# A change to a kernel

A Trainium2 kernel in Tile. Each change is traced through the code before it is run; then its result is given, and at the end why.

## The inputs

From the reference program:

~~~python
D_MODEL = 1024
BATCH = 1
SEQ = 256
DEPTH = 1
LA_HEADS = 4
LA_DK = 128
LA_DV = 128
LA_QK = LA_HEADS * LA_DK
LA_V = LA_HEADS * LA_DV
CONV_K = 4
CHUNK = 64
DIFF_HEADS = 4
DIFF_DH = 64
DIFF_DV = 2 * DIFF_DH
DIFF_QK = DIFF_HEADS * 2 * DIFF_DH
DIFF_V = DIFF_HEADS * DIFF_DV
Q_BLOCK = 128
NUM_BUCKETS = 32
MAX_DISTANCE = 128
D_MIX = LA_V + DIFF_V
SPLIT_SIZES = [3 * LA_QK if False else 2 * LA_QK + LA_V, LA_V, LA_HEADS, LA_HEADS, DIFF_QK, DIFF_QK, DIFF_V]
SPLIT_IDX = [int(s) for s in np.cumsum(SPLIT_SIZES)[:-1]]
IN_DIM = int(sum(SPLIT_SIZES))
LA_CONV_DIM = 2 * LA_QK + LA_V
D_FF = -(-(8 * D_MODEL // 3) // 256) * 256
NORM_EPS = 1e-6
GLA_HEADS = 4
GLA_DK = 64
GLA_DV = 128
GLA_LOWRANK = 16
GLA_TAU = 16.0
GLA_CHUNK = 64
MOBA_HEADS = 8
MOBA_DH = 64
MOBA_BLOCK = 256
MOBA_TOPK = 3
MOBA_QCHUNK = 128
REL_BUCKETS = 32
REL_MAX_DIST = 128
MEM_LEN = 256
MEM_HEADS = 4
MEM_DH = 128
N_GROUPS = 4
EXPERTS_PER_GROUP = 8
N_EXPERTS = N_GROUPS * EXPERTS_PER_GROUP
def setup_inputs(seed=0):
    out = dict(first_inputs(seed))
    for name, value in second_inputs(seed + 1).items():
        if name != "x":
            out[name + "_2"] = value
    return out
def setup_inputs(seed=0):
    import zlib
    import numpy as np
    out = dict(_drawn_inputs(seed))
    spreads = {}
    factors = {'lambda_q2': 2.771,
     'lambda_k2': 6.929,
     'g_mem_2': 7.671,
     'g_mix_2': 2.674,
     'g_gla_head_2': 3.499,
     'g_cross_2': 6.492,
     'b_router_group_2': 21.424,
     'b_router_expert_2': 57.512,
     'g_final_2': 8.049,
     'g_moe_2': 8.0}
    for name, (base, spread) in spreads.items():
        noise = np.random.default_rng([zlib.crc32(name.encode()), seed]).standard_normal(out[name].shape)
        drawn = base * np.exp(spread * noise) if base else spread * noise
        out[name] = __import__('jax').numpy.asarray(drawn.astype(out[name].dtype))
    for name, factor in factors.items():
        out[name] = (out[name] * factor).astype(out[name].dtype)
    return out
~~~

## The kernel

This version passes the check below. Parts that the changes do not touch are left out, as marked.

~~~python
import math
from contextlib import ExitStack
import numpy as np
import concourse.bass as bass
import concourse.tile as tile
from concourse import mybir
import concourse._compat as _compat
def _quiet(msg, *args, **kwargs):
    pass
_compat.warn_once_per_call_stack = _quiet
_compat.log.warn_once_per_call_stack = _quiet
F32 = mybir.dt.float32
# ... lines 13 to 19 left out
T, D = 256, 1024
NEG = -1.0e30
DFF = 2816
NE, DE = 32, 512
# ... lines 24 to 47 left out
    same = (s // 64) == (c // 64)
# ... lines 49 to 64 left out
def onehot_strip():
    bk = t5_buckets()
    oh = np.zeros((33, 384), np.float32)
    for n in range(384):
        rel = min(n - 127, 255)
        oh[bk[rel] if rel >= 0 else 32, n] = 1.0 if rel >= 0 else NEG
    return oh
def colmajor(v):
    v = np.asarray(v)
    return v.reshape(-1, 128).T
def pack_small(I):
    g = lambda n: np.asarray(I[n])
    P = Pack()
    P.add("attn_norm", colmajor(g("attn_norm_w")[0]))
    P.add("ffn_norm", colmajor(g("ffn_norm_w")[0]))
    P.add("g_mix", colmajor(g("g_mix_2")[0]))
    P.add("g_cross", colmajor(g("g_cross_2")[0]))
    P.add("g_moe", colmajor(g("g_moe_2")[0]))
    P.add("g_mem", colmajor(g("g_mem_2")))
    P.add("conv", g("conv_w")[0].reshape(4, 12, 128).transpose(2, 1, 0))
    P.add("la_norm", g("la_norm_w")[0].reshape(128, 1))
    P.add("diff_norm", g("diff_norm_w")[0].reshape(128, 1))
    P.add("gla_norm", g("g_gla_head_2")[0].T)
    P.add("lam_q", np.stack([g("lambda_q1")[0], g("lambda_q2")[0]], 1))
    P.add("lam_k", np.stack([g("lambda_k1")[0], g("lambda_k2")[0]], 1))
    P.add("a_log", np.broadcast_to(g("a_log")[0], (128, 4)))
    P.add("dt_bias", np.broadcast_to(g("dt_bias")[0], (128, 4)))
    ba = np.zeros((1024, 8), np.float32)
    ba[:] = g("w_in")[0][:, 2048:2056]
    P.add("w_ba", ba.reshape(8, 128, 8).transpose(1, 0, 2))
    P.add("w_alr", g("w_in_2")[0][:, 1536:1552].reshape(8, 128, 16).transpose(1, 0, 2))
    P.add("w_alpha", np.concatenate([g("w_alpha_up_2")[0], g("b_alpha_2")[0][None]], 0))
    rb = np.concatenate([g("rel_bias"), g("rel_bias_2")], 1)
    P.add("rel_bias", np.concatenate([rb, np.ones((1, 12), np.float32)], 0))
    wr = np.concatenate([g("w_router_group_2")[0], g("w_router_expert_2")[0]], 1)
    P.add("w_rt", wr.reshape(8, 128, 36).transpose(1, 0, 2))
    P.add("b_rt", np.broadcast_to(np.concatenate([g("b_router_group_2")[0], g("b_router_expert_2")[0]]), (128, 36)))
    P.add("final_norm", colmajor(g("final_norm_w")))
    return P
RD = D ** -0.5
MEM = ((0, 1), (2,), (3,))
ORDER = ("k", "q", "v", "z", "dq", "dk", "dv")
TABLE = {AF.Exp: 0, AF.Ln: 1, AF.Silu: 2, AF.Sigmoid: 3}
TICK = 3413.0
WARM = 0.0
NS1 = 178
NWARM = 18
NKEEP = 5
NAFT = 1
NC1 = 128 + CAP
# ... lines 115 to 124 stand in the diff
           ("vector", "gpsimd"): 155, ("scalar", "gpsimd"): 170, ("gpsimd", "gpsimd"): 95}
    def __init__(self):
        self.free = dict.fromkeys(("tensor", "vector", "scalar", "gpsimd", "sync"), 0.0)
        self.dma, self.step = 0.0, 0.0
        self.tick, self.full, self.cols, self.recent = 0, False, 0.0, []
        self.table = None
        self.wr, self.rd = {}, {}
    def cost(self, eng, op, out, ins):
        n = 1
        for s in out.shape[1:]:
            n *= s
        if eng == "tensor":
            if op == "transpose":
                return max(56, 0.85 * n)
            m = ins[0].shape[-1]
            if ins[0].dtype == F32R:
                return max(109, 0.4225 * n)
            if m == 64:
                return max(80, n) if ins[0].shape[0] == 64 else max(110, 0.95 * n)
            return max(110 if m < 64 else 214, 1.68 * n)
        if n == 1 or op == "tensor_reduce":
            n = 1
            for s in ins[0].shape[1:] if ins else ():
                n *= s
        if eng == "scalar":
            return 0.714 * n + 150
        if eng == "vector":
            return n / 0.96 + (130 if any(i.space == PSUM for i in ins) else 65)
        return 0.84 * n + 36 if op == "memset" else 2.1 * n + 150
    def clock(self, t, c, n):
        k = int((t + c) / TICK)
        if k > self.tick:
            self.full = k == self.tick + 1 and self.cols >= 3300
            self.tick, self.cols = k, 0.0
        self.cols += n
        self.recent = [(a, b) for a, b in self.recent if a > t - TICK] + [(t, n)]
        return c if self.full else 2 * c
    def warm(self):
        t = self.free["tensor"]
        return sum(b for a, b in self.recent if a > t - TICK) >= WARM
    def at(self, ap, eng):
        t, e = self.wr.get(ap.tensor.name, (0.0, eng))
        return t + self.LAT.get((e, eng), 60 if e != eng else 0)
    def note(self, eng, op, args, kw):
        isap = lambda v: hasattr(v, "tensor") and hasattr(v, "ap")
        out = args[0]
        ins = [a for a in (*args[1:], *kw.values()) if isap(a)]
        t = self.free[eng]
        if op == "activation" and args[2] in TABLE and TABLE[args[2]] != self.table:
            t += 1283
# ... lines 175 to 223 left out
class Stream:
    def __init__(self, K, plan):
# ... lines 226 to 235 left out
        self.after = lambda: None
        self.raw = [K.raw.tile([128, 2048], F32, name=f"wr{i}") for i in range(RAW)]
        self.hl = [[K.hl.tile([128, 1024], F32R, name=f"w{c}{i}") for c in "hl"] for i in range(HLB)]
    def load(self, upto=RAW):
        while self.loaded < len(self.units) and self.loaded < self.freed + upto:
            src, k, n = self.units[self.loaded]
            w = self.raw[self.loaded % RAW].rearrange("p (k n) -> p k n", n=n)
# ... lines 243 to 248 left out
    def split(self):
        name, u, k0, kk, n, last = self.pieces[self.nsplit]
        hi, lo = self.hl[self.nsplit % HLB]
        self.K.split(self.raw[u % RAW][:, k0 * n:(k0 + kk) * n], hi, lo)
# ... lines 253 to 256 left out
    def pump(self):
        m = self.K.m
        now = m.free["tensor"]
        while self.nsplit < min(self.used + HLB - 1, len(self.pieces)):
            u = self.pieces[self.nsplit][1]
            if u >= self.loaded or m.wr[self.raw[u % RAW].tensor.name][0] > max(now, m.free["vector"]):
# ... lines 263 to 266 left out
    def when(self):
        m = self.K.m
        i = self.used
        if i < self.nsplit:
            return m.at(self.hl[i % HLB][1], "tensor")
        u = self.pieces[i][1]
        return max(m.wr[self.raw[u % RAW].tensor.name][0] if u < self.loaded else 0.0, m.free["vector"]) + 2300
    def next(self, name):
# ... lines 275 to 279 left out
        _, _, _, kk, n, _ = self.pieces[i]
        hi, lo = (w.rearrange("p (k n) -> p k n", n=n) for w in self.hl[i % HLB])
        return hi, lo, kk
class Experts:
    def __init__(self, K, pool):
        self.K, self.slots, self.units, self.n, self.early = K, [], {}, 0, True
# ... lines 286 to 290 left out
        self.more(pool, range(NRE))
# ... lines 292 to 294 left out
    def fetch(self, slot, e, q, cut=False):
        nc, I = self.K.nc, self.K.I
# ... lines 297 to 309 left out
    def load(self, upto):
# ... lines 311 to 314 left out
        if self.n == len(self.order) - 2 and upto >= len(self.order):
# ... lines 316 to 319 left out
            for i, (w, _) in enumerate(two):
# ... lines 321 to 324 left out
class Trans:
    def __init__(self, K, pool, n, name, now=True):
        self.pool, self.n, self.name, self.h = pool, n, name, None
        self.half, self.scale, self.r, self.rb = [], [], None, None
        if now:
            self.make()
    def make(self):
        if self.h is None:
            self.h, self.l = ([self.pool.tile([128, 2, T], F32R, name=self.name + c, tag="g") for _ in range(self.n // 2)]
                              for c in "hl")
    def need(self, k):
        if self.half and k % 4 == 0:
            yield self.half[k // 4]
    def rbc(self, n=2):
        return self.rb[:, None, :].to_broadcast([128, n, T])
    def hi(self, k):
        return self.h[k // 2][:, k % 2]
    def lo(self, k):
        return self.l[k // 2][:, k % 2]
class K:
    def __init__(self, tc, nc, I, out, coff, soff, taps=None):
        self.tc, self.I, self.out = tc, I, out
# ... lines 347 to 387 left out
        while not all(c.done for c in until):
# ... lines 389 to 402 left out
    def take(self, n=1):
        while len(self.freeb) < n:
            yield (n,)
        b = [self.freeb.pop(0) for _ in range(n)]
# ... lines 407 to 468 left out
        ps = [taken[:2], taken[2:]]
        for half in range(2):
            if half:
                for d in second:
                    yield d
            for n in range(2):
                k = 4 * half
                while k < 4 * half + 4:
                    yield self.S.when()
                    hi, lo, kk = self.S.next(name)
                    for t in range(2):
                        for k1 in range(kk):
                            self.rows(ps[n][t], x, k + k1, t, hi[:, k1], lo[:, k1], k + k1 == 0, k + k1 == 7)
                            yield 0
                        if k + kk == 8:
                            self.residual(ps[n][t], t, n, ss)
                    k += kk
                if half:
                    self.give(*ps[n])
                    self.finish(done[n])
    def finish(self, c):
        c.done, c.ready = True, self.m.step
    def residual(self, ps, t, n, ss):
        nc = self.nc
        xs = self.x[t][:, n * 512:(n + 1) * 512]
        nc.vector.tensor_tensor(xs, ps, xs, op=ALU.add)
        nc.scalar.activation(self.junk, xs, AF.Square, scale=RD, accum_out=ss[:, t, n:n + 1])
    def to_sb(self, x, dst, scale=1.0):
        nc = self.nc
        def f(i, b):
            o = dst[i]
            if len(b.shape) == 2:
                if len(o.shape) == 3:
                    o = o.rearrange("p a b -> p (a b)")
                nc.scalar.activation(o, b, AF.Copy, scale=x.r[:, i:i + 1])
            elif scale == 1.0:
                nc.vector.tensor_tensor(o, b, x.rbc(), op=ALU.mult)
            else:
                nc.vector.scalar_tensor_tensor(o, b, scale, x.rbc(), op0=ALU.mult, op1=ALU.mult)
        return f
    def rsqrt(self, out, in_, scale, eps):
        nc = self.nc
        nc.vector.tensor_scalar(out, in_, scale, eps, op0=ALU.mult, op1=ALU.add)
        nc.gpsimd.tensor_tensor(out, out, self.mhalf[:, :out.shape[1]], op=ALU.pow)
    def split(self, src, hi, lo):
        self.nc.scalar.activation(hi, src, AF.Copy)
        self.nc.vector.tensor_tensor(lo, src, hi.bitcast(F32), op=ALU.subtract)
    def const(self, name):
        o, n = self.coff[name]
        return self.cst[0][:, o:o + n] if o < NC1 else self.cst[1][:, o - NC1:o - NC1 + n]
    def small(self, name):
        o, n = self.soff[name]
        return self.sml[0][:, o:o + n] if o < NS1 else self.sml[1][:, o - NS1:o - NS1 + n]
    def row_bc(self, v, name):
        w = [self.g1([128, 512], name) for _ in range(2)]
        for n in range(2):
            self.nc.gpsimd.dma_start(w[n], bass.AP(tensor=v.tensor, offset=v.offset + n * 512, ap=[[0, 128], [1, 512]]))
        return w
    def g1(self, shape, name, dt=F32):
        return self.G1.tile(shape, dt, name=name, tag="g")
    def g2(self, shape, name, dt=F32):
        return self.G2.tile(shape, dt, name=name, tag="g")
    def sums(self):
        return self.sm.tile([128, 2, 2], F32, name="nss", tag="nss", bufs=8)
    def squares(self, x, ss, bank):
        nc = self.nc
        for n in range(2):
            for t in range(2):
                xs = x[t][:, n * 512:(n + 1) * 512]
                if t == 0 or n:
                    nc.scalar.activation(self.junk, xs, AF.Square, scale=RD, accum_out=ss[:, t, n:n + 1])
                else:
                    nc.vector.scalar_tensor_tensor(bank, xs, 1.0 / D, xs, op0=ALU.mult, op1=ALU.mult,
                                                   accum_out=ss[:, t, n:n + 1])
    def inv_rms(self, ss, t=slice(0, 2)):
        r = self.sm.tile([128, 2], F32, name="nr", tag="nr", bufs=8)[:, t]
        self.nc.vector.scalar_tensor_tensor(r, ss[:, t, 0], 1e-6, ss[:, t, 1], op0=ALU.add, op1=ALU.add)
        self.nc.gpsimd.tensor_tensor(r, r, self.mhalf[:, t], op=ALU.pow)
        return r
    def norm_chains(self, x, g, out, done, scale):
        out.half = [Chain(self.norm_half(x, n, g, out, done[n])) for n in range(2)]
        out.scale = [Chain(self.spread(out, scale))]
        return [scale, *out.half, *out.scale]
    def norm_half(self, x, n, g, out, after):
        nc = self.nc
        yield after
        out.make()
        for k in (4 * n, 4 * n + 2):
            bank = yield from self.take()
            b = bank.rearrange("p (k n) -> p k n", k=2)
            for kk in range(2):
                for t in range(2):
                    nc.tensor.transpose(b[:, kk, t * 128:(t + 1) * 128], x[t][:, (k + kk) * 128:(k + kk + 1) * 128], self.ident)
            yield
            self.gained(b, g, out, k)
            self.give(bank)
            yield 0
    def gained(self, b, g, out, k):
        gk = [g[:, k + kk:k + kk + 1] for kk in range(2)]
        for kk in range(2):
            self.nc.scalar.activation(out.hi(k + kk), b[:, kk], AF.Copy, scale=gk[kk])
        for kk in range(2):
            self.nc.vector.scalar_tensor_tensor(out.lo(k + kk), b[:, kk], gk[kk], out.hi(k + kk).bitcast(F32),
                                                op0=ALU.mult, op1=ALU.subtract)
    def rms(self, ss, out, after):
        for d in after:
            yield d
        out.r = self.inv_rms(ss)
        yield out.r
    def spread(self, out, scale):
        yield scale
# ... lines 580 to 586 stand in the diff
        out.rb = rb
    def log1pexp(self, out, x, t1, t2, t3):
        nc = self.nc
        nc.vector.scalar_tensor_tensor(t1, x, -1.0, x, op0=ALU.mult, op1=ALU.min)
        yield t1
        nc.scalar.activation(t2, t1, AF.Exp)
        yield t2
        nc.vector.tensor_scalar(t1, t2, 1.0, None, op0=ALU.add)
        nc.vector.scalar_tensor_tensor(t2, t1, 1.0, t2, op0=ALU.subtract, op1=ALU.subtract)
        yield t1
        nc.scalar.activation(out, t1, AF.Ln)
        nc.scalar.activation(t3, out, AF.Exp, scale=-1.0)
        yield t3
        nc.vector.tensor_tensor(t2, t2, t3, op=ALU.mult)
        nc.vector.tensor_tensor(out, out, t2, op=ALU.subtract)
    def plan(self):
        I = self.I
        w1, w2 = I["w_in"][0], I["w_in_2"][0]
        wo, wo2, wco = I["w_out"][0], I["w_out_2"][0], I["w_co_2"][0]
        wgu, wd = I["w_gate_up"][0], I["w_down"][0]
        wkv, pg, pm = I["w_ckv_2"][0], I["w_proj_gla_2"][0], I["w_proj_moba_2"][0]
        cols = lambda w, c0, nk=8: [(w[k * 128:(k + 4) * 128, c0:c0 + 512], 4, 512) for k in range(0, nk, 4)]
        rows = lambda w, k0, k1: [(w[k * 128:(k + 2) * 128, :], 2, 1024) for k in range(k0, k1, 2)]
        outp = lambda w: [(w[h * 512:h * 512 + 512, n * 512:(n + 1) * 512], 4, 512) for h in range(2) for n in range(2)]
        mem = lambda i: [("mem", [(wkv[:, j * 256:(j + 1) * 256], 8, 256)]) for j in MEM[i]]
        start = dict(k=512, q=0, v=1024, z=1536, dq=2056, dk=2568, dv=3080)
        p = [*((n, cols(w1, start[n])) for n in ORDER),
             *mem(0), ("o1", outp(wo)), *mem(1)]
        nf = DFF // 256
        down = lambda f: ("f", [(wd[f * 256:(f + 1) * 256, :], 2, 1024)])
        for f in range(nf):
            p.append(("f", [(wgu[:, c:c + 256], 8, 256) for c in (f * 256, DFF + f * 256)]))
            if f:
                p.append(down(f - 1))
        p += [down(nf - 1), *mem(2), ("gqk", cols(w2, 0)), ("gv", cols(w2, 512)), ("gr", cols(w2, 1024)),
              ("qm", cols(w2, 1552)), ("km", cols(w2, 2064)), ("vm", cols(w2, 2576))]
        for h in range(2):
            p += [("zg", cols(w2, 3088 + h * 512)), ("zm", cols(w2, 4112 + h * 512))]
        for h in range(2):
            p += [("pg", cols(pg, h * 512, 4)), ("pm", cols(pm, h * 512, 4))]
        wcq = I["w_cq_2"][0]
        p += [("o2", outp(wo2))] + [("cq", [(wcq[:, c:c + 256], 8, 256)]) for c in (0, 256)] + [("o3", rows(wco, 0, 4))]
        return p
    def build(self):
        tc = self.tc
        with ExitStack() as top:
            P = lambda name, bufs, **kw: top.enter_context(tc.tile_pool(name=name, bufs=bufs, **kw))
            self.c = P("cst", 1)
            psum = P("psum", 1, space=PSUM)
            self.dram = P("dram", 1, space=DRAM)
            self.sm = P("sm", 2)
            top.enter_context(tc.manual_schedule())
            self.banks = [psum.tile([128, 512], F32, name=f"bank{i}") for i in range(8)]
            self.freeb, self.turn = list(self.banks), 0
# ... lines 641 to 646 stand in the diff
            self.raw = Q("raw", 1)
            with tc.tile_pool(name="g2a", bufs=NG2A, side="right") as self.G2:
                self.begin()
                self.block1_attn()
            self.experts = Experts(self, P("early", 1, side="right", reuse_waits="tile"))
            with tc.tile_pool(name="g2", bufs=NG2, side="right", reuse_waits="tile") as self.G2:
                self.S.after = lambda: self.experts.load(min(self.experts.n + NAFT, NRE))
                self.block1_ffn()
                out = self.mixer()
            self.rt = P("rt", 1, side="right", reuse_waits="tile")
            self.experts.more(P("rawt", 1, side="right", reuse_waits="tile"), range(NRT))
            self.S.after = lambda: self.experts.load(self.experts.n + NAFT)
            self.S.after()
            self.drive(self.norm_, [out])
            self.mem_attn()
            prj.close()
            A = P("moe", 1, side="left", reuse_waits="tile")
# ... lines 664 to 670 stand in the diff
        nc, I = self.nc, self.I
        self.mhalf = self.c.tile([128, 8], F32, name="mhalf")
        nc.gpsimd.memset(self.mhalf, -0.5)
        self.ones = self.c2.tile([128, 128], F32, name="ones")
        nc.gpsimd.memset(self.ones, 1.0)
        self.x = x = [self.c.tile([128, D], F32, name=f"x{t}") for t in range(2)]
        for t, q in enumerate((nc.sync, nc.scalar)):
            q.dma_start(x[t], I["x"][0, t * 128:(t + 1) * 128, :])
        self.cst = [self.c.tile([128, NC1], F32, name="cst1"),
                    self.c2.tile([128, I["consts"].shape[1] - NC1], F32, name="cst2")]
        self.sml = [self.c2.tile([128, NS1], F32, name="sml1"),
                    self.c2.tile([128, I["small"].shape[1] - NS1], F32, name="sml2")]
        nc.sync.dma_start(self.cst[0], I["consts"][:, :NC1])
        nc.sync.dma_start(self.sml[0], I["small"][:, :NS1])
        self.junk = self.c2.tile([128, 512], F32, name="junk")
        self.cut = self.c2.tile([128, 232], F32, name="cut")
        self.S = Stream(self, self.plan())
        self.S.load(2)
        nc.sync.dma_start(self.sml[1], I["small"][:, NS1:])
        nc.sync.dma_start(self.cst[1], I["consts"][:, NC1:])
        self.S.load()
        self.ident = self.const("ident")
        for _ in range(NWARM):
            self.mm(self.banks[0][:, :128], self.ones, self.ones, True, True)
    def bias_strip(self, after):
        nc = self.nc
        oh = self.g2([33, 384], "oneh")
        nc.sync.dma_start(oh, self.I["onehot"])
        yield after
        b = yield from self.take()
        self.mm(b[:12, :384], self.small("rel_bias")[:33], oh, True, True)
        s = self.g2([12, 384], "bts")
        nc.scalar.activation(s, b[:12, :384], AF.Copy)
        self.give(b)
        self.btd = self.dram.tile([12, 384], F32, name="btd", tag="btd")
        nc.gpsimd.dma_start(self.btd, s)
    def load_bias(self, h0):
        dst = self.g2([128, 2, 256], "btab")
        a = self.btd[h0:h0 + 2, :]
        self.nc.gpsimd.dma_start(dst, bass.AP(tensor=a.tensor, offset=a.offset, ap=[[1, 128], [384, 2], [1, 256]]))
        return dst
    def scores(self, s, q, k):
        self.mm(s[:, 0:128], q[:, 0:128], k[:, 128:256], True, True)
        self.mm(s[:, 128:384], q[:, 128:256], k, True, True)
    def softmax(self, s, bias):
        nc = self.nc
        parts = ((0, 128), (128, 384))
        zs, nms = [], []
        for s_, b in zip(s, bias):
            nm = self.sm.tile([128, 2], F32, name="smm", tag="smm", bufs=8)
            z = self.g2([128, 384], "smz")
# ... lines 722 to 724 left out
            zs.append(z)
            nms.append(nm)
        out = []
        for z, nm in zip(zs, nms):
            rs = self.sm.tile([128, 2], F32, name="sme", tag="sme", bufs=8)
            p = self.g2([128, 384], "smp")
# ... lines 731 to 736 left out
    def probs_T(self, p):
# ... lines 738 to 741 left out
        pT = self.g2([128, 3, 128], "pT")
# ... lines 743 to 773 left out
        for hi, lo, src, sc in part:
            nc.scalar.activation(hi, src, AF.Copy, scale=sc)
        for hi, lo, src, sc in part:
            nc.vector.scalar_tensor_tensor(lo, src, sc, hi.bitcast(F32), op0=ALU.mult, op1=ALU.subtract)
        self.give(bank)
    def conv_silu(self, raw, which):
        nc = self.nc
        conv = self.small("conv").rearrange("p (c i) -> p c i", i=4)
        ys = {}
        for h in range(5):
            if h < 4:
                src = raw[h // 2][:, h % 2]
                cw = conv[:, which * 4 + h]
                y = ys[h] = self.cv.tile([128, T], F32, name="cy", tag="cy")
                nc.scalar.activation(y, src, AF.Copy, scale=cw[:, 3:4])
                for i in range(3):
                    d = 3 - i
                    nc.vector.scalar_tensor_tensor(y[:, d:], src[:, :T - d], cw[:, i:i + 1], y[:, d:],
                                                   op0=ALU.mult, op1=ALU.add)
            if h == 0:
                continue
            yield ys[h - 1]
            yv = ys[h - 1].rearrange("p (t n) -> p t n", t=2)
            if which == 2:
                nc.scalar.activation(self.vT[(h - 1) // 2][:, (h - 1) % 2], yv, AF.Silu)
                continue
            dst = self.kq[h - 1][:, :, 1 - which]
            nc.scalar.activation(dst, yv, AF.Silu)
            sq = self.cv.tile([128, 2, 128], F32, name="lsq", tag="lsq", bufs=2)
            nc.gpsimd.tensor_tensor(sq, dst, dst, op=ALU.mult)
            self.sqs.append((which, h - 1, sq))
            if h % 2 == 0:
                yield sq
                self.sumsq()
    def sumsq(self):
        while self.sqs:
            which, h, sq = self.sqs.pop(0)
            for t in range(2):
                col = (which * 2 + t) * 4 + h
                self.mm(self.ssp[:, col:col + 1], sq[:, t], self.ones[:, 0:1], True, True)
    def block1_attn(self):
        with self.tc.tile_pool(name="cv", bufs=2, side="right") as self.cv:
            self.block1_attn_()
        for t in range(2):
            self.tap(f"xa{t}", self.x[t])
    def block1_attn_(self):
        nc = self.nc
        ss = self.sums()
        xT = Trans(self, self.XT, 8, "xT")
        self.squares(self.x, ss, self.banks[7])
        n0 = self.norm_chains(self.x, self.small("attn_norm"), xT, [self.m.wr[self.x[1].tensor.name][0]] * 2,
# ... lines 825 to 832 stand in the diff
            v=lambda: self.job_ws("v", xT, 8, self.to_sb(xT, vr)),
            z=lambda: self.job_as("z", xT, 8, lambda t, b: nc.scalar.activation(
                zs[t].rearrange("p h n -> p (h n)"), b, AF.Silu, scale=xT.r[:, t:t + 1])),
            dq=lambda: self.job_ws("dq", xT, 8, self.to_sb(xT, qd, 0.125)),
            dk=lambda: self.job_ws("dk", xT, 8, self.to_sb(xT, [x[:, :, ::-1] for x in kd])),
# ... lines 838 to 844 stand in the diff
            heads.append(Chain(self.diff_head(h, qd, kd, vd, jdk, jdv, cat, heads[h - 2:h - 1])))
        self.memT = Trans(self, self.G1, 8, "memT")
        mem = Chain(self.mem_norm(jz))
        strip = Chain(self.bias_strip(jk))
        self.ss = self.sums()
        self.mk = [self.g1([128, 2, T], "mk") for _ in range(2)]
        self.mv = [self.g1([128, 4, 128], "mv") for _ in range(2)]
        self.mem_jobs(0, mem)
        done = self.marks()
        jo = self.job(self.job_out("o1", cat, self.ss, [delta], heads, done))
        self.mem_jobs(1, mem)
        self.next_norm("ffn_norm", done)
        self.drive([*n0, delta, strip, *heads, mem, *self.norm_], [jo, mem])
    def marks(self):
        return [Chain(None) for _ in range(2)]
    def next_norm(self, g, done):
        xT = self.xT = Trans(self, self.XT, 8, "xT", False)
        self.norm_ = self.norm_chains(self.x, self.small(g), xT, done, Chain(self.rms(self.ss, xT, done)))
    def mem_jobs(self, i, *deps):
        for j in MEM[i]:
            self.job(self.job_half(j, *deps))
    def job_half(self, j, *deps):
        for d in deps:
            yield d
        n, x = j % 2, self.memT
        b = yield from self.take()
        for k0 in range(0, 8, 4):
            yield self.S.when()
            hi, lo, kk = self.S.next("mem")
            for k1 in range(4):
                k = k0 + k1
                for c in range(2):
                    o = b[:, c * 256:(c + 1) * 256]
                    cs = slice(c * 128, (c + 1) * 128)
                    if j < 2:
                        self.mm(o, hi[:, k1, cs], x.hi(k), k == 0 and c == 0, False)
                        self.mm(o, hi[:, k1, cs], x.lo(k), False, False)
                        self.mm(o, lo[:, k1, cs], x.hi(k), False, k == 7)
                    else:
                        self.rows(o, x, k, c, hi[:, k1], lo[:, k1], k == 0 and c == 0, k == 7)
                    yield 0
        if j < 2:
            self.nc.scalar.activation(self.mk[n], b.rearrange("p (c n) -> p c n", c=2), AF.Copy)
        else:
            for t in range(2):
                self.nc.scalar.activation(self.mv[t][:, 2 * n:2 * n + 2], b[:, t * 256:(t + 1) * 256].rearrange("p (h n) -> p h n", h=2), AF.Copy)
        self.give(b)
    def mem_norm(self, after):
        nc = self.nc
        yield after
        m = [[self.g2([128, 512], "memx") for _ in range(2)] for _ in range(2)]
# ... lines 896 to 921 left out
    def delta(self, xT, kr, qr, vr, zs, jk, jq, jv, jz, cat):
# ... lines 923 to 929 left out
        for k in range(8):
            yield from xT.need(k)
            self.mm(b[:8, :T], wba[:, 0, k], xT.hi(k), k == 0, False)
            self.mm(b[:8, :T], wba[:, 0, k], xT.lo(k), False, False)
            self.mm(b[:8, :T], wba[:, 1, k], xT.hi(k), False, k == 7)
        baT = self.g2([8, T], "baT")
        V.tensor_tensor(baT, b[:8, :T], xT.rb[:8], op=ALU.mult)
# ... lines 937 to 957 left out
        trg = self.g2([128, 8, 64], "trg")
# ... lines 959 to 972 left out
        ET = self.g2([128, 8, 64], "ET")
        egq = [self.g2([128, 8, 64], "egq") for _ in RR]
# ... lines 975 to 987 left out
        self.kq = kq = [self.g2([128, 2, 2, 128], "kq") for _ in range(4)]
        self.vT = [self.g2([128, 2, 2, 128], "vT") for _ in range(2)]
# ... lines 990 to 997 left out
        for t in range(2):
# ... lines 999 to 1003 left out
            k_ = self.g2([128, 4, 2, 64], "KE")
# ... lines 1005 to 1020 left out
        kb, kd, av = [None] * 2, [None] * 2, [None] * 2
        MM = [None] * 2
        def masked(l):
            mks = self.g2([128, 2, 4, 64], "mk")
# ... lines 1025 to 1029 left out
        for l in range(6):
            pts = []
            for t in range(2):
# ... lines 1033 to 1038 left out
                pt = self.g2([128, 4, 64], "ipt")
# ... lines 1040 to 1046 left out
            for t in range(2):
# ... lines 1048 to 1051 left out
                m2 = self.g2([128, 2, 4, 64], "im")
# ... lines 1053 to 1072 left out
            if l == 0:
                yield 0
                for t in range(2):
# ... lines 1076 to 1080 left out
                    kb[t], kd[t] = self.g2([128, 4, 128], "kb"), self.g2([128, 4, 128], "kd")
                    V.tensor_tensor(kb[t], b, hb(BB, t, 128), op=ALU.mult)
                    for h in range(4):
                        nc.scalar.activation(kd[t][:, h], b[:, h], AF.Copy, scale=st[:, EKD, t * 4 + h:t * 4 + h + 1])
                    self.give(bank)
            if l == 1:
                qs = [self.g2([128, 4, 2, 64], "qs") for _ in range(2)]
# ... lines 1088 to 1100 left out
        for t in range(2):
# ... lines 1102 to 1106 left out
            av[t] = self.g2([128, 4, 128], "av")
# ... lines 1108 to 1111 left out
        for t in range(2):
# ... lines 1113 to 1118 left out
            wT.append(self.g2([128, 4, 128], "wT"))
# ... lines 1120 to 1129 left out
            u.append(self.g2([128, 4, 128], "u"))
# ... lines 1131 to 1134 left out
        for t in range(2):
            vn = self.g2([128, 4, 128], "vn")
            ob = yield from self.take()
            O = ob.rearrange("p (h n) -> p h n", h=4)
            for j in range(2):
# ... lines 1140 to 1155 left out
                if not (t == 1 and j == 1):
                    bank = yield from self.take()
                    SP = bank.rearrange("p (h n) -> p h n", h=4)
                    for h in range(4):
                        self.mm(SP[:, h], kd[t][R, h], vsrc[R, h], True, True)
                    S2 = self.g2([128, 4, 128], "S")
# ... lines 1162 to 1175 left out
            y = self.g2([128, 4, 128], "lay")
            for h in range(4):
                V.scalar_tensor_tensor(y[:, h], O[:, h], f[:, h:h + 1], zs[t][:, h], op0=ALU.mult, op1=ALU.mult)
# ... lines 1179 to 1181 left out
            else:
                yield 0
                yield from self.to_T(y0, cat, 0, 0, self.small("la_norm"))
                yield y
                yield from self.to_T(y, cat, 0, 1, self.small("la_norm"))
# ... lines 1187 to 1200 left out
    def diff_head(self, h, qd, kd, vd, jdk, jdv, cat, after):
# ... lines 1202 to 1212 left out
        for m in range(2):
            R = RR[m]
            self.scores(s[m], qd[h // 2][R, h % 2], kd[h // 2][R, h % 2])
# ... lines 1216 to 1223 left out
        p = self.g2([128, 384], "dp")
# ... lines 1225 to 1234 left out
        self.mm(pv[:, 0], pT[:, 0], vd[0][:, h], True, True)
        self.mm(pv[:, 1], pT[:, 1], vd[0][:, h], True, False)
        self.mm(pv[:, 1], pT[:, 2], vd[1][:, h], False, True)
        f = yield from self.inv_norm(pv, 2, 1e-5)
        y = self.g2([128, 2, 128], "dy")
# ... lines 1240 to 1246 left out
        b, hi = bank[:, :T], cat.hi(4 + h)
        nc.scalar.activation(hi, b, AF.Copy, scale=self.dn)
        V.scalar_tensor_tensor(cat.lo(4 + h), b, self.dn, hi.bitcast(F32), op0=ALU.mult, op1=ALU.subtract)
        self.give(bank)
    def block1_ffn(self):
        nc, I = self.nc, self.I
# ... lines 1253 to 1256 left out
        x2 = self.xT = Trans(self, self.XT, 8, "xT", False)
# ... lines 1258 to 1261 left out
    def job_ffn(self, xT, ss, done):
# ... lines 1263 to 1265 left out
        def gate_up(f):
# ... lines 1267 to 1285 left out
            ht = Trans(self, self.G2, 2, "fh")
            for c in range(2):
                w = self.g2([128, 2, T], "fgu")
# ... lines 1289 to 1307 left out
                        yield 0
                    if f == nf - 1:
                        self.residual(acc[n][t], t, n, ss)
                if f == nf - 1:
                    self.give(*acc[n])
                    self.finish(done[n])
        prev = None
        for f in range(nf):
            ht = yield from gate_up(f)
            if prev is not None:
                yield from down(f - 1, prev)
            prev = ht
        for b in gub:
            self.give(*b)
        yield from down(nf - 1, prev)
    def final_norm(self, ss, out, done):
        nc, I = self.nc, self.I
        V = nc.vector
        gb = self.row_bc(I["final_norm_w"], "gb")
        for d in done:
            yield d
        r = self.inv_rms(ss)
        yield r
        for h in out.half:
            yield h
        ss2 = self.sums()
        for n in range(2):
            for t in range(2):
                xs = self.x[t][:, n * 512:(n + 1) * 512]
                V.scalar_tensor_tensor(xs, xs, r[:, t:t + 1], gb[n], op0=ALU.mult, op1=ALU.mult)
                nc.scalar.activation(self.junk, xs, AF.Square, scale=RD, accum_out=ss2[:, t, n:n + 1])
            yield 0
        r2 = self.inv_rms(ss2)
        yield r2
        V.tensor_tensor(r2, r2, r, op=ALU.mult)
        out.r = r2
        yield r2
    def mixer(self):
        nc, I = self.nc, self.I
        xT, n2 = self.xT, self.norm_
        V = nc.vector
        G = lambda n, shp=(4, 128): self.g2([128] + list(shp), n)
        F = lambda ap: ap.rearrange("p a b -> p (a b)")
        qk, vg, rg, vm = [[G(n) for _ in range(2)] for n in ("gqk", "vg", "rg", "vm")]
        qm, km = [[G("qkm", (2, T)) for _ in range(2)] for _ in range(2)]
        jqk = self.job(self.job_ws("gqk", xT, 8, lambda i, b: V.tensor_tensor(
            qk[i].rearrange("p (c a) n -> p c (a n)", c=2), b, xT.rbc(), op=ALU.mult)))
        jgv = self.job(self.job_as("gv", xT, 8, self.to_sb(xT, vg)))
        jgr = self.job(self.job_as("gr", xT, 8, lambda t, b: nc.scalar.activation(
            F(rg[t]), b, AF.Silu, scale=xT.r[:, t:t + 1])))
# ... lines 1358 to 1364 stand in the diff
                V.tensor_tensor(sg[2 * z + i], b, xT.rbc(), op=ALU.mult)
                nc.scalar.activation(sg[2 * z + i], sg[2 * z + i], AF.Sigmoid)
            jz.append(self.job(self.job_ws(n, xT, 8, sigm)))
        og, om = Trans(self, self.G2, 4, "og"), Trans(self, self.G2, 4, "om")
        gla = Chain(self.gla(xT, qk, vg, rg, jqk, jgv, jgr, og))
# ... lines 1370 to 1376 stand in the diff
                s_ = sg[half * 4 + i]
                V.tensor_tensor(s_, b, s_, op=ALU.mult)
            def merged(i, b, half=half):
                s0, s1 = sg[half * 4 + i], sg[half * 4 + 2 + i]
                V.tensor_tensor(s1, b, s1, op=ALU.mult)
                V.tensor_tensor(s1, s0, s1, op=ALU.add)
                self.split(s1, mg.h[half * 2 + i], mg.l[half * 2 + i])
            self.job(self.job_ws("pg", og, 4, gated, gla))
            halves.append(self.job(self.job_ws("pm", om, 4, merged, *pairs)))
        self.ss = self.sums()
        done = self.marks()
        jo = self.job(self.job_out("o2", mg, self.ss, halves[:1], halves[1:], done))
        self.drive([*n2, gla, *pairs], halves)
        self.next_norm("g_cross", done)
        return jo
    def gla(self, xT, qk, vg, rg, jqk, jgv, jgr, og):
        nc = self.nc
        V = nc.vector
        RR = [slice(0, 64), slice(64, 128)]
        G = lambda n, shp=(4, 128): self.g2([128] + list(shp), n)
        F = lambda ap: ap.rearrange("p a b -> p (a b)")
        wa = self.g2([128, 2, 128], "walr", F32R)
        self.split(self.small("w_alr"), wa[:, 0], wa[:, 1])
        wa = wa.rearrange("p s (k n) -> p s k n", n=16)
        alr = self.g2([32, T], "alr")
        nc.gpsimd.memset(alr, 1.0)
        yield xT.half[1]
        yield xT.scale[0]
        b = yield from self.take()
        for k in range(8):
            self.mm(b[:16, :T], wa[:, 0, k], xT.hi(k), k == 0, False)
            self.mm(b[:16, :T], wa[:, 0, k], xT.lo(k), False, False)
            self.mm(b[:16, :T], wa[:, 1, k], xT.hi(k), False, k == 7)
        yield
        V.tensor_tensor(alr[:16], b[:16, :T], xT.rb[:16], op=ALU.mult)
        yield
        for t in range(2):
            self.mm(b[:, t * 256:(t + 1) * 256], alr[:17, t * 128:(t + 1) * 128], self.small("w_alpha")[:17], True, True)
        z, la, t1, t2, t3 = (G(n, (512,)) for n in ("gz", "gla", "gt1", "gt2", "gt3"))
        yield
        V.tensor_copy(z, b)
        self.give(b)
        yield from self.log1pexp(la, z, t1, t2, t3)
        V.scalar_tensor_tensor(la, z, 0.0, la, op0=ALU.min, op1=ALU.subtract)
        V.tensor_scalar(la, la, 1.0 / 16.0, None, op0=ALU.mult)
        z = t1 = t2 = t3 = None
        yield
        bp = yield from self.take()
        for blk in range(2):
            for t in range(2):
# ... lines 1427 to 1443 left out
        qs, ki, qe, kd = G("gqs"), G("gki"), G("gqe"), G("gkd")
        V.scalar_tensor_tensor(F(qs), F(qk[0]), 0.125, F(e1), op0=ALU.mult, op1=ALU.mult)
        V.tensor_tensor(F(ki), F(qk[1]), F(e2), op=ALU.mult)
        V.tensor_tensor(F(kd), F(qk[1]), F(e4), op=ALU.mult)
# ... lines 1448 to 1465 left out
        for i in range(4):
            nc.tensor.transpose(b[:, i], kd[:, i], self.ident)
# ... lines 1468 to 1471 left out
        qs = ki = kd = None
# ... lines 1473 to 1475 left out
        for n in range(3):
# ... lines 1477 to 1483 left out
            s_ = [G("gS", (2, 128)) for _ in range(2)]
# ... lines 1485 to 1524 left out
    def moba_pair(self, blk, qm, km, vm, jkm, jvm, om, after):
# ... lines 1526 to 1563 left out
        self.split(bank[:, :T], om.hi(blk), om.lo(blk))
        self.give(bank)
    def mem_attn(self):
        nc = self.nc
        xT, n3 = self.xT, self.norm_
        q = [self.g1([128, 2, T], "cq") for _ in range(2)]
        jq = [self.job(self.job_cq(xT, q[i])) for i in range(2)]
        co = Trans(self, self.G1, 4, "co")
# ... lines 1572 to 1600 left out
    def job_o3(self, co, heads, ss, done):
        taken = yield from self.take(4)
        ps = [taken[:2], taken[2:]]
        for k in (0, 1, (2, 3)):
# ... lines 1605 to 1610 left out
            for n in range(2):
                for t in range(2):
                    for (hi, lo, _), k in zip(w, ks):
# ... lines 1614 to 1620 left out
    def router(self, done, ss):
# ... lines 1622 to 1627 left out
        hT = [self.g1([128, 2, T], "hT") for _ in range(4)]
# ... lines 1629 to 1652 left out
        for _ in range(NKEEP):
# ... lines 1654 to 1691 left out
        def best_experts():
            m1, o1 = yield from first_max(el, 8, 8, e8)
# ... lines 1694 to 1700 left out
            return m1, o1, m2, o2, a8
# ... lines 1702 to 1710 left out
        (m1, o1, m2, o2, a8), (go, pg) = res
# ... lines 1712 to 1731 left out
        V.tensor_tensor(tt, m2, m1, op=ALU.subtract)
# ... lines 1733 to 1766 left out
    def mem_head(self, h, q, jq, co, after):
# ... lines 1768 to 1782 left out
        p = self.g1([128, 2, T], "cp")
# ... lines 1784 to 1797 left out
        pT = self.g1([128, 2, T], "cpT")
# ... lines 1799 to 1801 left out
        for m in range(2):
            self.mm(bank[:, :T], self.mv[m][:, h], pT[:, m], m == 0, m == 1)
        yield
        self.split(bank[:, :T], co.hi(h), co.lo(h))
        self.give(bank)
    def moe(self, A):
        tc, nc, I = self.tc, self.nc, self.I
# ... lines 1809 to 1827 left out
        def weights_T(n, pw, pwT=None):
# ... lines 1829 to 1831 left out
            if pwT is None:
                pwT = self.rt.tile([128, T], F32, name="pwT", tag="pwT")
            V.tensor_copy(pwT[:n * CAP], b[:n * CAP, :T])
            return pwT
        def gate_up(n, xe, ws):
            g = [self.bank() for _ in range(2)]
# ... lines 1838 to 1841 left out
            sg = A.tile([128, DE], F32, name="sg", tag="sg")
            R = slice(0, n * CAP)
            nc.scalar.activation(sg[R], g[0][R], AF.Silu)
            V.tensor_tensor(sg[R], g[1][R], sg[R], op=ALU.mult)
            return sg
# ... lines 1847 to 1884 left out
        def square(c, t):
            junk = A.tile([128, 512], F32, name="junk", tag="sg")
# ... lines 1887 to 1909 left out
        most = nc.values_load(self.most[0:1, 0:1], min_val=0, max_val=T)
# ... lines 1911 to 1934 left out
        pwb = weights_T(2, oh, more[:, 512:512 + T])
# ... lines 1936 to 1941 left out
        with tc.If(most > CAP):
            with tc.For_i(0, NE, 1) as e:
# ... lines 1944 to 1949 left out
                for _ in range(1, T // CAP):
# ... lines 1951 to 1972 left out
def kernel(**inputs):
# ... lines 1974 to 1979 left out
    out = nc.dram_tensor("out_0_dram", (1, T, D), F32, kind="ExternalOutput").ap()
# ... lines 1981 to 1984 left out
~~~

## The check

Each version is built for the chip and then run in the instruction-level simulator with its race detector on. The run must end, and the outputs must be finite and agree with the reference within bounds. A version can fail by a data race, a semaphore race, a deadlock, NaN or inf, wrong values, a read of memory that it has not written, or a refusal by the build. The simulator fills memory that was never written with NaN and refuses most reads of bytes that still belong to an earlier tile. Tile gives a tile its slot at its first write; tiles of one tag take their slots in the order in which the code first writes them, while other ready work may be reordered; a deadlock over slots is found when the kernel is built.

## Change 1, to the kernel above

~~~diff
--- before.py
+++ after.py
@@ -115,10 +115,11 @@
 RAW = 3
 HLB = 4
 NXT = 8
-NG1 = 20
-NG2A = 22
-NG2 = 17
-NRL, NRT, NRE = 14, 4, 5
+NM1 = 8
+NG1 = 12
+NG2A = 34
+NG2 = 13
+NRL, NRT, NRE = 14, 3, 6
 class Pace:
     LAT = {("tensor", "vector"): 200, ("tensor", "scalar"): 200, ("vector", "tensor"): 205, ("scalar", "tensor"): 225,
            ("gpsimd", "tensor"): 300, ("scalar", "vector"): 142, ("vector", "scalar"): 128, ("vector", "vector"): 127,
@@ -580,7 +581,7 @@
         b = yield from self.take()
         for t in range(2):
             self.mm(b[:, t * 128:(t + 1) * 128], out.r[:, t:t + 1].to_broadcast([128, 128]), self.ident, True, True)
-        rb = self.g1([128, T], "rb")
+        rb = self.M1.tile([128, T], F32, name="rb", tag="g")
         yield
         self.nc.scalar.activation(rb, b[:, :T], AF.Copy)
         self.give(b)
@@ -641,6 +642,7 @@
             prj = ExitStack()
             Q = lambda name, bufs: prj.enter_context(tc.tile_pool(name=name, bufs=bufs, side="left"))
             self.c2 = Q("cst2", 1)
+            self.M1 = Q("m1", NM1)
             self.G1 = Q("g1", NG1)
             self.XT = Q("xt", NXT)
             self.hl = Q("hl", 1)
@@ -664,7 +666,7 @@
             raw = lambda i: 11 + (len(self.S.units) - i) % RAW
             hl = lambda i: 7 + (len(self.S.pieces) - i) % HLB
             self.experts.more(P("rawl", 1, side="left", reuse_waits="tile"),
-                              [raw(3), raw(2), 6, 5, raw(1), hl(4), hl(3), 2, hl(2), 0, 4, hl(1), 1, 3])
+                              [0, 1, raw(3), raw(2), 6, 5, raw(1), hl(4), hl(3), 2, hl(2), 4, hl(1), 3])
             self.experts.early = False
             self.moe(A)
     def begin(self):
@@ -825,8 +827,8 @@
                               Chain(self.rms(ss, xT, [])))
         pair = lambda n, f: [f([128, 2, T], n) for _ in range(2)]
         kr, qr, vr = pair("kr", self.g2), pair("qr", self.g2), pair("vr", self.g2)
-        qd, kd = pair("dqk", self.g1), pair("dqk", self.g1)
-        zs, vd = [[self.g1([128, 4, 128], n) for _ in range(2)] for n in ("zs", "vd")]
+        qd, kd = pair("dqk", self.g2), pair("dqk", self.g2)
+        zs, vd = [[self.g2([128, 4, 128], n) for _ in range(2)] for n in ("zs", "vd")]
         jobs = dict(
             k=lambda: self.job_ws("k", xT, 8, self.to_sb(xT, kr)),
             q=lambda: self.job_ws("q", xT, 8, self.to_sb(xT, qr)),
@@ -838,7 +840,7 @@
             dv=lambda: self.job_as("dv", xT, 8, self.to_sb(xT, vd)))
         jobs = {n: self.job(jobs[n]()) for n in ORDER}
         jk, jq, jv, jz, jdk, jdv = (jobs[n] for n in ("k", "q", "v", "z", "dk", "dv"))
-        cat = Trans(self, self.G1, 8, "cat")
+        cat = Trans(self, self.M1, 8, "cat")
         delta = Chain(self.delta(xT, kr, qr, vr, zs, jk, jq, jv, jz, cat))
         heads = []
         for h in range(4):
@@ -1358,7 +1360,7 @@
         jqm = self.job(self.job_ws("qm", xT, 8, self.to_sb(xT, qm, 0.125)))
         jkm = self.job(self.job_ws("km", xT, 8, self.to_sb(xT, [x[:, :, ::-1] for x in km])))
         jvm = self.job(self.job_as("vm", xT, 8, self.to_sb(xT, vm)))
-        sg = [self.g1([128, 2, T], "msg") for _ in range(8)]
+        sg = [(self.g1 if i < 6 else self.g2)([128, 2, T], "msg") for i in range(8)]
         jz = []
         for z, n in enumerate(("zg", "zm", "zg", "zm")):
             def sigm(i, b, z=z):
@@ -1370,7 +1372,7 @@
         pairs = []
         for b in range(4):
             pairs.append(Chain(self.moba_pair(b, qm, km, vm, jkm, jvm, om, pairs[b - 2:b - 1])))
-        mg = Trans(self, self.G1, 8, "mg")
+        mg = Trans(self, self.M1, 8, "mg")
         halves = []
         for half in range(2):
             def gated(i, b, half=half):
~~~

### Trace

1. The diff, hunk by hunk.
 - Constants: `NM1 = 8` is new. `NG1` goes 20→12, `NG2A` 22→34, `NG2` 17→13, `NRT` 4→3 and `NRE` 5→6.
 - `spread`: `rb` moves from pool g1 to `self.M1`, tag "g".
 - `build`: pool "m1" is opened on the left before g1.
 - `more(... "rawl")`: the list of 14 slot numbers is reordered.
 - `block1_attn_`: `dqk` (4 tiles), `zs` (2) and `vd` (2) move g1→g2.
 - `cat` (8 tiles) moves g1→M1.
 - `mixer`: msg tiles 6 and 7 move g1→g2.
 - `mg` (8 tiles) moves g1→M1.

2. Space. A "g" slot is [128,2,256] F32, 2 KiB per partition. On the left, 20 slots become 8+12, still 40 KiB. A raw weight tile is [128,2048] F32, 8 KiB. If an early slot has that size, the later right side was 17·2+5·8 = 74 KiB and is now 13·2+6·8 = 74 KiB. The attention phase holds 34·2 = 68 KiB plus cv: two `cy` of 1 KiB, two `lsq` of 1 KiB and the small `wba`, `lastat`, `ea` and `egl` make about 73.3 KiB, below the 74 that already fits beside the same left side. After g2 closes, early plus rawt is 9 slots before and after. No refusal follows.

3. The slot list. The new list is 0, 1, raw(3), raw(2), 6, 5, raw(1), hl(4), hl(3), 2, hl(2), 4, hl(1), 3. That is 14 entries, with 0 to 6 each once and four hl and three raw values, so it is a permutation. It moves the first two slots, now over M1, to the front; `reuse_waits="tile"` remains on the pool. No index leaves the range.

4. Does M1 hold `rb` plus `cat`? `rb` is tile 1. `Trans(..., 8, ...)` makes 4 h and 4 l tiles, so the total is 9 for 8 slots, and the ninth needs `rb` finished. The delta chain writes `cat` 0 to 3 (4 tiles). Heads 0 and 1 write h[2] and l[2]; heads 2 and 3 write h[3] and l[3]. Heads 2 and 3 read `kd[h // 2]`, that is kd[1], which the dk job makes from `x.rbc()`. The dv job uses `x.r`, and delta's `xT.rb[:8]` read is an early ancestor of its output. The last `rb` reads therefore precede the write that needs the slot. Closed by data flow.

5. The next `rb`, for ffn_norm: `rms` does `for d in after: yield d` over both marks. Each mark is finished in `job_out` only after the second half's `rows`, so all of `cat` has been read. In the mixer, `merged` writes mg.h/mg.l per half and i. The last pair, half 1 and i=1, reads `sg[half * 4 + 2 + i]` = sg[7], whose `sigm` is the last `rb` reader. One `rb` and 7 mg tiles come first, and the ninth tile follows that read. M1 closes here too.

6. Attention in g2: 12 more slots for 8 more tiles (dqk 4, zs 2, vd 2). Writers and readers keep their names and dtypes. Growth exceeds the new demand, so this is no tighter than before.

7. G1 at 12, attention and the feed-forward. `memT = Trans(self, self.G1, 8, "memT")` gives 8 tiles, `mk` 2 and `mv` 2: 12, the whole pool. When does memT die? `MEM = ((0, 1), (2,), (3,))`, and `job_half(3)` reads `x.hi(k)` for all k through `rows`. In `plan`, `*mem(2)` comes after the last `down`, so job 3 runs after the whole feed-forward. `mv[0]` and `mv[1]` are both first written by job 2, in the o1 phase: `for t in range(2): ... self.mv[t]`. During the feed-forward all 12 slots are held, and mk and mv are held until `mem_attn`.

8. Who else writes g1 in that stretch? `final_norm` opens with `gb = self.row_bc(I["final_norm_w"], "gb")`, which takes two `self.g1([128, 512])` tiles and writes them at once by `nc.gpsimd.dma_start`, before `for d in done: yield d`. The demand is 12+2 = 14 against 12. Under the old constant, with cat, dqk, zs and vd finished, it was 14 plus one `rb`, 15 of 20, which fits.

9. Can gb wait harmlessly for memT? The two writes need memT slots, released only after PE runs job 3. If gb is issued at the start of the feed-forward, the gpsimd queue holds it ahead of later gpsimd work; the Trainium skill's PSUM page calls that engine's queue strict FIFO. The ffn norm's `inv_rms` uses `nc.gpsimd.tensor_tensor(... op=ALU.pow)`, and the gate/up path needs that scale before PE gets to job 3. A pow behind gb closes a cycle: gb → job 3 → feed-forward → pow → gb. If the chain starts only in the mixer's drive, job 3 depends on nothing behind gb that the printed lines show, and it can drain. The lines of `block1_ffn` that start the chain are left out. The prefetch position before the first yield, and `mem(2)` placed as work after the feed-forward, make an early gb plausible.

10. G2 at 13 in the mixer. qk, vg, rg, vm, qm and km make 12, `og` 4, `om` 4, and now msg 2, plus walr, alr, five gate temporaries, and two `smz` tiles with `smp` and `pT` per MoBA pair. Near the end, og 4, om 2, msg 2, vm 2, one qm, one km and the pair's `btab` are 13, leaving no slot for a softmax that writes two z tiles. Those z tiles would wait for tiles whose last readers wait on the pairs (`pm` needs `*pairs`, and the second `pg` waits behind the first `pm` in the stream). This happens only if gla and the second zm finish before the last pair; the pacing code is left out.

11. `mem_attn` in g1: mk 2, mv 2, cq 2, co 4 hold 10 slots at most while two heads use `cp` and `cpT`. A `cp` yields to its `cpT`, and co's second pair arrives late, so one head at a time can proceed. `hT` comes only after `done[0]`, when co's first pair has been read. No cycle is forced.

12. Weighing. Operand legality, space, M1 and the slot list hold. Slot counts in the shrunken pools do not hold clearly: g1 is full with memT, mk and mv when gb is written without a preceding wait, and g2 lost four slots while gaining two tiles. Both lead to a cycle over slots, found at the build, ahead of any numerical effect. Neither is certain, since the drive order is left out. The forecast is a deadlock, with passing a real possibility.

Verdict before the run: it deadlocks (chance of passing: 42 in 100).

### Result

The version deadlocked.

~~~text
DeadlockException: Deadlock detected!
Tile mv_197 (needed by I-2267, InstActivation from kernel.py::213) is waiting for a slot of tag 'g' of pool 'g1' (bufs=12); all of that tag's slots are held by gb_2183, gb_2184, memTh_186, memTh_187, memTh_188, memTh_189, memTl_190, memTl_191, memTl_192, memTl_193, mk_195, mk_196.
If the tiles on a line above must be live at the same time, raise bufs= for their tag or give some of them another tag.
  line 1983, in kernel: with tile.TileContext(nc) as tc:
~~~

## Trying a fix

Step 8 found it: 14 tiles against `bufs=12`. `gb_2183` and `gb_2184`, eight memT tiles and two `mk` hold g1, so `mv_197` gets no slot. A repair can house `gb` elsewhere; m1 suits it, since `cat` is finished before the feed-forward and `mg` comes later.

~~~diff
--- before.py
+++ after.py
@@ -522,5 +522,5 @@
         return self.sml[0][:, o:o + n] if o < NS1 else self.sml[1][:, o - NS1:o - NS1 + n]
     def row_bc(self, v, name):
-        w = [self.g1([128, 512], name) for _ in range(2)]
+        w = [self.M1.tile([128, 512], F32, name=name, tag="g") for _ in range(2)]
         for n in range(2):
             self.nc.gpsimd.dma_start(w[n], bass.AP(tensor=v.tensor, offset=v.offset + n * 512, ap=[[0, 128], [1, 512]]))
~~~

g1 then needs exactly 8+2+2 = 12 slots, and m1 holds two `gb` beside at most two `rb` before `mg`. The slot size stays 2 KiB, so no pool grows. The `gb` loads wait only for reads of `cat`, which finish before the feed-forward. The remaining risk is a deadlock hidden until now in g2 with 13 slots or in g1 during `mem_attn` and the router, whose allocations are partly left out. Chance of passing: 72 in 100.

The patched version passed the check.

The pass bears out the count of 12 for g1 in that stretch and ends the doubt over g2 and the later g1 phases for the check; the patched version was not run on a chip. It cures the fault, since `gb` no longer competes with `mv`, and every line of the change stands. Given up is some freedom: the `gb` loads now wait for slots that `cat` held.

## Why change 1 failed

What the trace left out is the order. `plan` puts job 2's pieces in `*mem(1)`, after `("o1", outp(wo))`, and `block1_attn_` drives only until `[jo, mem]`, so job 2 could still be open when the feed-forward began. `final_norm` writes `gb` before its first yield, so `gb` came ahead of the first `mv`.

No holder could then let go: `memT` is read until job 3, after the last `down`, `mk` is kept for `mem_attn`, and `gb` is read only after the feed-forward marks. Likely the feed-forward was itself held up behind the copy of job 2's bank into `mv`: its stream pieces follow job 2's, and the scalar engine that makes the copy also makes the `hi` half of each later weight split. The lines that start the feed-forward's chains are left out.

The rule, from the message, is that tiles of one tag that must be live together need that many slots. Before the change `NG1 = 20` left room for them all.

On a chip. The build stops while the instructions are being ordered, so no program exists and nothing reaches a chip.

The trace in hindsight. Step 8 decided it: `gb` is written before any wait, and the demand is 14 "against 12". Steps 9 and 12 reversed the roles, though.

Step 7 is false in "During the feed-forward all 12 slots are held": when `gb` was written `mv` held none, so 10 were held, and `gb` made 12. Its "in the o1 phase" for job 2 is false too: `plan` puts `*mem(1)` after o1's pieces, and `mv` was still without a slot once `gb` had its two. Step 12 repeats the error in "g1 is full with memT, mk and mv when gb is written". Step 9's "The two writes need memT slots" is false too: `gb` held its slots and `mv` waited, so the cycle does not need the `pow` on the gpsimd queue. Step 9 also guessed an early `gb` over left-out lines; the message bears that out.

Step 10 left a doubt over g2, and step 11 found no forced cycle in `mem_attn`. The patched version keeps both arrangements and passes, which settles them for the check; step 12's "Both lead to a cycle over slots" is therefore false for g2.

To carry over. When a change shrinks a pool, count every tile of its tag that is live at once, including one prefetched before its chain's first yield, and ask whether an earlier-declared tile is still unwritten and would be the one left without a slot.
